# A change to a kernel

A Trainium2 kernel in raw Bass. Each change is traced through the code before it is run; then its result is given, and at the end why.

## The inputs

From the reference program:

~~~python
D_MODEL = 2048
BATCH = 1
SEQ = 256
DEPTH = 1
CHUNK = 64
N_BRANCH = 4
BRANCH_WIDTH = D_MODEL // 2
POOL_WIDTH = BRANCH_WIDTH
POOL_WINDOWS = (2, 4, 8, 16)
POOL_GROUP = POOL_WIDTH // len(POOL_WINDOWS)
SSD_INNER = BRANCH_WIDTH
SSD_HEADDIM = 64
SSD_HEADS = SSD_INNER // SSD_HEADDIM
SSD_STATE = 128
SSD_GROUPS = 4
SSD_HPG = SSD_HEADS // SSD_GROUPS
SSD_CONV = 4
SSD_CONV_DIM = SSD_INNER + 2 * SSD_GROUPS * SSD_STATE
SSD_NORM_GROUPS = SSD_GROUPS
HGRN_KDIM = 128
HGRN_HEADS = BRANCH_WIDTH // HGRN_KDIM
HGRN_VDIM = BRANCH_WIDTH // HGRN_HEADS
HGRN_KEY_WIDTH = HGRN_HEADS * HGRN_KDIM
HGRN_VAL_WIDTH = HGRN_HEADS * HGRN_VDIM
MEM_TOKENS = 256
MEM_HEADS = 4
MEM_WIDTH = BRANCH_WIDTH
MEM_HEAD_DIM = MEM_WIDTH // MEM_HEADS
IN_SPLITS = (POOL_WIDTH, SSD_INNER, SSD_CONV_DIM, SSD_HEADS,
             HGRN_KEY_WIDTH, HGRN_KEY_WIDTH, HGRN_VAL_WIDTH, HGRN_VAL_WIDTH,
             MEM_WIDTH, N_BRANCH * D_MODEL)
IN_COLS = sum(IN_SPLITS)
N_EXPERTS = 64
~~~

The reference program's inputs, by name, type and shape:

~~~text
x: float32 [1, 256, 2048]
mem: float32 [1, 256, 2048]
w_in: float32 [1, 2048, 17424]
conv_w: float32 [1, 4, 2048]
conv_b: float32 [1, 2048]
dt_bias: float32 [1, 16]
a_log: float32 [1, 16]
d_skip: float32 [1, 16]
ssd_norm: float32 [1, 1024]
pool_w: float32 [1, 4, 256, 256]
pool_scale: float32 [1, 1024]
hgrn_lb: float32 [1, 1024]
hgrn_norm: float32 [1, 128]
w_mem_kv: float32 [1, 2048, 2048]
w_branch: float32 [1, 4, 1024, 2048]
w_o: float32 [1, 2048, 2048]
ln1_g: float32 [1, 2048]
ln1_b: float32 [1, 2048]
w_router: float32 [1, 2048, 64]
router_bias: float32 [1, 64]
w_exp_gate: float32 [1, 64, 2048, 256]
w_exp_up: float32 [1, 64, 2048, 256]
w_exp_down: float32 [1, 64, 256, 2048]
w_sh_gate: float32 [1, 2048, 256]
w_sh_up: float32 [1, 2048, 256]
w_sh_down: float32 [1, 256, 2048]
ln2_g: float32 [1, 2048]
ln2_b: float32 [1, 2048]
~~~

## The kernel

This version passes the check below. Parts that the changes do not touch are left out, as marked.

~~~python
import concourse.bass as bass
from concourse import mybir
from concourse.alu_op_type import AluOpType as ALU
f32 = mybir.dt.float32
f32r = mybir.dt.float32r
i32 = mybir.dt.int32
u8 = mybir.dt.uint8
ACT = mybir.ActivationFunctionType
AX = mybir.AxisListType
P = 128
D = 2048
S = 256
TT = S // P
KT = D // P
# ... lines 15 to 21 stand in the diff
N_X = 4
N_KV = 16
N_P0 = N_X + N_KV
N_M0 = N_P0 + PARTS * UP
N_O0 = N_M0 + DBLK * UM
N_S0 = N_O0 + 2 * DBLK
N_D0 = N_S0 + 4
N_UNITS = N_D0 + 2
START = 1
RAW, SPLIT = 3, 2
# ... lines 32 to 42 left out
def build_trunk(nc, units, params, hnorm, wdt, dtb, alog, poolm, poolw, xtok, lnp, wrt, rbias, wgu, wd, out):
# ... lines 44 to 46 left out
    xhi = at("xhi", 0, [P, KT, S], f32r)
    xlo = at("xlo", 16, [P, KT, S], f32r)
# ... lines 49 to 52 left out
    later = at("later", 88.5, [P, P])
    upto = at("upto", 89, [P, P])
    before = at("before", 89.5, [P, P])
    ones = at("ones", 90, [P, P])
# ... lines 57 to 63 left out
    small = at("small", 94.25, [P, 16, 8])
    kT = at("kT", 96, [P, 8, S])
    vmem = at("vmem", 104, [P, TT, 4 * UC])
    yT = at("yT", 112, [P, 4, 8, S])
# ... lines 68 to 79 left out
    poolwt = tmp("poolwt", [P, 2, UC])
    upool = tmp("upool", [P, TT, UC])
    dpool = tmp("dpool", [P, 2, S])
    qm = tmp("qm", [P, 2, S])
    vm = tmp("vm", [P, 2, UC])
    prob = tmp("prob", [P, TT, S])
# ... lines 86 to 101 left out
    ta = tmp("ta", [P, 3, 4, P])
# ... lines 103 to 114 left out
    yhi = [at(f"yhi{n}", o, [P, UK, S], f32r) for n, o in enumerate((96, 144, 160, 176))]
    ylo = [at(f"ylo{n}", o + 8, [P, UK, S], f32r) for n, o in enumerate((96, 144, 160, 176))]
    ghi = at("merged_hi", 112, [P, KT, S], f32r)
    glo = at("merged_lo", 128, [P, KT, S], f32r)
    sig = at("sig", 192, [P, 4, 2 * S])
    macc = at("macc", 200, [P, 2 * S])
# ... lines 121 to 164 left out
    bank = [nc.alloc_psum_tensor(f"bank{b}", [P, 512], f32) for b in range(8)]
# ... lines 166 to 168 left out
    hi_done, lo_done, unit_used = sem("hi_done"), sem("lo_done"), sem("unit_used")
# ... lines 170 to 173 left out
    def cnt(i, per, k):
        return i * per + k
    def half_count(p, h):
        return p * UP + (N_KV + 2 * h)
    def dense(pe, n, u, out_bank, act_hi, act_lo, kofs, first, last, tokens_stationary):
        hi, lo = whi[u % SPLIT], wlo[u % SPLIT]
        pe.wait_ge(lo_done, n + 1)
        m = None
        for t in range(2):
            for k in range(UK):
                wh, wl = (w[:, k * UC:(k + 1) * UC] for w in (hi, lo))
                xh, xl = act_hi[:, kofs + k, :], act_lo[:, kofs + k, :]
                for j, (w, x) in enumerate(((wh, xh), (wh, xl), (wl, xh))):
                    if tokens_stationary:
                        lhsT, rhs = x[:, t * P:(t + 1) * P], w
                    else:
                        lhsT, rhs = w[:, t * P:(t + 1) * P], x
                    m = nc.tensor.matmul(out_bank[:, t * UC:(t + 1) * UC], lhsT, rhs,
                                         start=first and t == 0 and k == 0 and j == 0,
                                         stop=last and k == UK - 1 and j == 2, skip_group_check=True)
        m.then_inc(unit_used, 1)
        return m
# ... lines 196 to 206 left out
    mg = {n: sem("merge_" + n) for n in "y_hi y_lo gate_ok mul_ok block_ok ch".split()}
    og = {n: sem("out_" + n) for n in
# ... lines 209 to 217 left out
    def unit_wait(i, per, b, u):
        assert (b + u) % RAW == (b + u) % RAW and per % RAW == 0
        return (i * (per // RAW) + (b + u) // RAW + 1) * 16
# ... lines 221 to 223 left out
    def _(sp):
# ... lines 225 to 231 left out
        with sp.Fori(1, N_UNITS // RAW) as r:
            for u in range(RAW):
                sp.wait_ge(hi_done, r * RAW + (u + 1 - RAW))
                sp.wait_ge(lo_done, r * RAW + (u + 1 - RAW))
                sp.dma_start(raw[u][:, :], units[r * RAW + u]).then_inc(raw_full[u], 16)
# ... lines 237 to 253 left out
        for t in range(TT):
            sp.wait_ge(og["scaled_ok"], TT + t + 1)
# ... lines 256 to 262 left out
    def _(pool):
# ... lines 264 to 288 left out
        link(nc.gpsimd.affine_select(out=glt[:, :, :], in_=glt[:, :, :], compare_op=ALU.is_gt, fill=0.0, base=0,
                                     pattern=[[1, GROUPS], [-1, GROUPS]], channel_multiplier=0))
        assert chain[0] == N_CONST
        with pool.Fori(0, PARTS) as p:
            pool.wait_ge(s["cx_ps"], p + START)
# ... lines 294 to 299 stand in the diff
        for t in range(TT):
            pool.dma_start(htok[:, t, :], xtok[t * P:(t + 1) * P, :]).then_inc(og["x_in"], 16)
        pool.dma_start(wrt_raw[:, :, :], wrt).then_inc(og["w_in"], 16)
        pool.dma_start(lng[0][:, :], lnp[0].partition_broadcast(P)).then_inc(og["ln_in"], 16)
        pool.dma_start(lnb[0][:, :], lnp[1].partition_broadcast(P)).then_inc(og["ln_in"], 16)
        pool.wait_ge(unit_used, N_UNITS - N_X)
# ... lines 306 to 308 left out
    def _(pe):
        pe.wait_ge(lo_done, N_X)
        pe.wait_ge(const_ok, N_CONST)
        pe.wait_ge(dt_w, 2)
        for t in range(TT):
            for k in range(KT):
                for j, (x, w) in enumerate(((xhi, wdt_hi), (xlo, wdt_hi), (xhi, wdt_lo))):
                    m = nc.tensor.matmul(bank[7][:, 16 * t:16 * t + 16], x[:, k, t * P:(t + 1) * P], w[:, k, :],
                                         start=k == 0 and j == 0, stop=k == KT - 1 and j == 2)
        m.then_inc(dt_ps, 1)
        for h in range(NH):
            if h >= 3:
                pe.wait_ge(mem_read, h - 2)
            for j in range(2):
# ... lines 323 to 342 stand in the diff
                        pe.wait_ge(s["lev_ok"], cnt(p, 17, 1))
                    elif h == 7:
                        pe.wait_ge(s["up_ok"], cnt(p, 2, 1))
                    elif h == 8:
                        pe.wait_ge(s["up_ok"], cnt(p, 2, 2))
                m = dense(pe, p * UP + n, n, bank[h % 3], xhi, xlo, UK * j, j == 0, j == 1, h in (POOL, VAL))
            def mm(o, a, b, start=True, stop=True, **kw):
                return nc.tensor.matmul(o, a, b, start=start, stop=stop, **kw)
            def level(l):
# ... lines 352 to 354 left out
                pe.wait_ge(s["lev_ok"], cnt(p, 17, 2 * l + 1))
                for h in range(2):
                    if l < LEVELS - 1:
                        for t in range(TT):
                            sl = slice(t * P, (t + 1) * P)
                            m = mm(bank[6][:, (2 * h + t) * P:(2 * h + t + 1) * P], kk[:, h, sl], qq[:, h, sl])
# ... lines 361 to 379 stand in the diff
            for c in range(2):
                for t in range(TT):
# ... lines 382 to 411 stand in the diff
                                            prob[:, t, mt * P:(mt + 1) * P], ident[:, :])
            m.then_inc(s["pt_ps"], 1)
            half(5, 0)
            level(2)
            half(5, 1)
# ... lines 417 to 422 stand in the diff
                           mt == 0, mt == 1)
            m.then_inc(s["cx_ps"], 1)
            half(6, 0)
            level(4)
            half(6, 1)
            level(5)
            pe.wait_ge(s["xc_ok"], cnt(p, 2, 1))
# ... lines 430 to 436 left out
            pe.wait_ge(s["xc_ok"], cnt(p, 2, 2))
            pe.wait_ge(s["cx_ok"], p + 1)
            mm(bank[3][:, 0:S], cv[:, 2, 0:P], cv[:, 3, :])
            mm(bank[3][:, S:S + P], cv[:, 2, P:S], cv[:, 3, P:S]).then_inc(s["cb_ps"], 1)
            half(7, 1)
            level(7)
# ... lines 443 to 448 stand in the diff
                for (l, terms) in ((0, ((0, 0),)), (1, ((0, 1), (1, 2)))):
                    for i, (t, b) in enumerate(terms):
                        for r in range(2):
                            h = 2 * c + r
                            m = mm(bank[5][64 * r:64 * r + 64, c * S + l * P:c * S + (l + 1) * P],
# ... lines 454 to 456 left out
            pe.wait_ge(s["vh_ok"], p + 1 + START)
            pe.wait_ge(s["lev_ok"], cnt(p, 17, 17))
            for h in range(2):
                vs = [vh[:, t, h * P:(h + 1) * P] for t in range(TT)]
                mm(bank[7][:, h * S:h * S + P], vs[0], att[:, 2 * h, :])
# ... lines 462 to 501 stand in the diff
            if k2 == 0:
                pe.wait_ge(og["scaled_ok"], TT)
            if k2 >= 4:
                pe.wait_ge(og["lo_ok"], k2 - 3)
            for j in range(2):
# ... lines 507 to 509 left out
            mi.then_inc(og["tr_ps"], 1)
        pe.wait_ge(og["lo_ok"], KT // 2)
        pe.wait_ge(og["wlo_ok"], 1)
# ... lines 513 to 532 left out
        nc.tensor.matmul(bank[7][:, 2 * E:3 * E], ones[:, :], sel[:, 1, :], start=False, stop=True).then_inc(rt["rk_ps"], 1)
# ... lines 534 to 550 left out
        pe.sem_inc(unit_used, 2)
# ... lines 552 to 613 left out
    def _(act):
        for n in range(N_X):
            dst = (xhi, mhi)[n // 2]
            act.wait_ge(raw_full[n % RAW], (n // RAW + 1) * 16)
            nc.scalar.activation(dst[:, UK * (n % 2):UK * (n % 2) + UK, :].rearrange("p k t -> p (k t)"),
                                 raw[n % RAW][:, :], ACT.Copy).then_inc(hi_done, 1)
        act.wait_ge(dt_in, 16)
        nc.scalar.activation(wdt_hi[:, :, :].rearrange("p k t -> p (k t)"), wdt_raw[:, :], ACT.Copy).then_inc(dt_w, 1)
        def hi(n, u, count):
            act.wait_ge(raw_full[u % RAW], count)
            act.wait_ge(unit_used, n - N_X - SPLIT + 1)
            nc.scalar.activation(whi[u % SPLIT][:, :], raw[u % RAW][:, :], ACT.Copy).then_inc(hi_done, 1)
        def hi_first(n):
            act.wait_ge(raw_full[n % RAW], (n // RAW + 1) * 16)
            nc.scalar.activation(whi[n % SPLIT][:, :], raw[n % RAW][:, :], ACT.Copy).then_inc(hi_done, 1)
# ... lines 629 to 631 left out
        nc.scalar.activation(dts[:, 7, :], aneg[:, :], ACT.Exp).then_inc(dt_a, 1)
        act.wait_ge(dt_e, 1)
        nc.scalar.activation(dts[:, 2, :], dts[:, 1, :], ACT.Exp).then_inc(dt_l, 1)
# ... lines 635 to 637 left out
        nc.scalar.activation(small[:, 1, :], small[:, 0, :], ACT.Exp).then_inc(lb_x, 1)
        for h in range(NH):
            if h > 0:
                for j in range(2):
                    n = N_X + 2 * h + j
                    hi(n, n, (n // RAW + 1) * 16)
            act.wait_ge(unit_used, 2 * h + 2)
            if h < 4:
                o = kT[:, 2 * h:2 * h + 2, :]
# ... lines 647 to 660 stand in the diff
                    act.wait_ge(s["yp_ps"], p + START)
# ... lines 662 to 682 stand in the diff
                    nc.scalar.activation(fr[:, :, :], b3(2), ACT.Exp).then_inc(s["f_exp"], 1)
# ... lines 684 to 690 stand in the diff
                    act.wait_ge(unit_used, half_count(p, 4))
                    act.wait_ge(s["oss_ps"], p + START)
                    nc.scalar.activation(th[:, :, :], b3(0), ACT.Tanh, scale=0.5).then_inc(s["qt_ok"], 1)
                if u == 10:
                    act.wait_ge(unit_used, half_count(p, 5))
                    act.wait_ge(s["cv_ok"], 2 * p + START)
                    act.wait_ge(upz, 1)
                    nc.scalar.activation(up[:, 0:2, 3:3 + S], b3(1), ACT.Copy).then_inc(s["up_ok"], 1)
                    act.wait_ge(s["pt_ps"], p + 1 + START)
                    act.wait_ge(s["cx_ps"], p + START)
                    nc.scalar.activation(probT[:, :, :], b3(4), ACT.Copy).then_inc(s["pt_ok"], 1)
                if u == 12:
                    act.wait_ge(unit_used, half_count(p, 6))
                    nc.scalar.activation(up[:, 2:4, 3:3 + S], b3(2), ACT.Copy).then_inc(s["up_ok"], 1)
                    act.wait_ge(s["cv_ok"], cnt(p, 2, 1) + START)
                    act.wait_ge(s["yss_ps"], p + START)
                    nc.scalar.activation(tc[:, 0:2, :], cv[:, 0:2, :], ACT.Tanh, scale=0.5).then_inc(s["tc_ok"], 1)
                    act.wait_ge(s["cx_ps"], p + 1 + START)
                    nc.scalar.activation(yT[:, 3, bass.ts(p, 2), :], b3(3), ACT.Copy).then_inc(s["cx_ok"], 1)
                if u == 14:
                    act.wait_ge(unit_used, half_count(p, 7))
                    act.wait_ge(s["lev_ok"], cnt(p, 17, 1))
                    nc.scalar.activation(th[:, :, :], b3(0), ACT.Tanh, scale=0.5).then_inc(s["gt_ok"], 1)
                    act.wait_ge(s["cv_ok"], cnt(p, 2, 2) + START)
                    nc.scalar.activation(tc[:, 2:4, :], cv[:, 2:4, :], ACT.Tanh, scale=0.5).then_inc(s["tc_ok"], 1)
                if u == 16:
                    act.wait_ge(unit_used, half_count(p, 8))
                    act.wait_ge(s["o_ps"], p + START)
                    nc.scalar.activation(vh[:, :, :], b3(1), ACT.Copy).then_inc(s["vh_ok"], 1)
                if u == 17:
                    act.wait_ge(s["x_ps"], p + 1 + START)
                    nc.scalar.activation(attx[:, :, :], bank[6][:, 0:2 * P].rearrange("p (h l) -> p h l", h=2), ACT.Copy)\
                        .then_inc(s["x_ok"], 1)
# ... lines 724 to 731 stand in the diff
                    nc.scalar.activation(rh, rh, ACT.Sqrt).then_inc(s["osd_ok"], 1)
                    act.wait_ge(s["yvar_ok"], p + 1)
# ... lines 734 to 760 stand in the diff
                nc.scalar.activation(bnr[:, t, 1:2], bnr[:, t, 0:1], ACT.Sqrt).then_inc(og["sd_ok"], 1)
            for t in range(TT):
                v = (htok, acc)[k][:, t, :]
                act.wait_ge(og["ln_ch"], k * TT + t + 1)
                nc.scalar.activation(v, v, ACT.Identity, scale=bnr[:, t, 2:3], bias=bnr[:, t, 3:4]).then_inc(og["nrm_ok"], 1)
        act.wait_ge(og["w_in"], 32)
        nc.scalar.activation(wrt_st[:, :, 0:E], wrt_raw[:, :, :], ACT.Copy).then_inc(og["whi_ok"], 1)
        norm_part(0)
        for k2 in range(KT // 2):
            act.wait_ge(og["tr_ps"], k2 + 1)
            nc.scalar.activation(xhi[:, 2 * k2:2 * k2 + 2, :], bank[3 + k2 % 4][:, :].rearrange("p (k t) -> p k t", k=2),
                                 ACT.Copy).then_inc(og["hi_ok"], 1)
# ... lines 773 to 775 left out
        nc.scalar.activation(rsum[:, :], bank[7][:, 0:S], ACT.Copy).then_inc(rt["sum_ok"], 1)
# ... lines 777 to 779 left out
        nc.scalar.activation(score[:, :, :], bank[7][:, S:S + TT * E].rearrange("p (t e) -> p t e", t=TT), ACT.Exp,
                             scale=-1.0).then_inc(rt["exp_ok"], 1)
        for n in (N_D0, N_D0 + 1):
            hi(n, n, (n // RAW + 1) * 16)
        act.wait_ge(unit_used, N_D0 - 2 - N_X)
        nc.scalar.activation(sth[:, :], bank[0][:, :], ACT.Tanh, scale=0.5).then_inc(sh["th_ok"], 1)
        act.wait_ge(sh["a_ok"], 1)
        nc.scalar.activation(shi[:, :, :], sact[:, :].rearrange("p (c t) -> p c t", c=2), ACT.Copy).then_inc(sh["hi_ok"], 1)
        act.wait_ge(rt["rounds_ok"], 1)
        n_rounds = act.value_load(rounds[0:1, 0:1], min_val=1, max_val=4)
        with act.Fori(0, n_rounds) as b:
            def gathered(g, gu):
                act.wait_ge(ex["gu_free"], gu * 4 + 4)
                for k4 in (0, 2):
                    act.wait_ge(ex["ga_ps"], b * (4 * PAIRS + 4) + (g * 4 + k4 + 1) + START)
                    nc.scalar.activation(xg[:, 4 * k4:4 * k4 + 4, :], bank[0][:, :].rearrange("p (k s) -> p k s", k=4),
                                         ACT.Copy).then_inc(ex["xg_act"], 1)
            gathered(0, b * PAIRS)
            with act.Fori(0, PAIRS) as pair:
                it = b * PAIRS + pair
                act.wait_ge(ex["gu_free"], it * 4 + 8)
                nc.scalar.activation(eth[:, :], bank[3][:, 0:FE], ACT.Tanh, scale=0.5).then_inc(ex["th_ok"], 1)
# ... lines 802 to 807 left out
                act.wait_ge(ex["sc_ps"], b * (8 * PAIRS + 8) + (pair * 8 + 8))
# ... lines 809 to 816 left out
    def _(dve):
        V = nc.vector
        def lo(u, n, dst=None, src_hi=None):
            dve.wait_ge(hi_done, n + 1)
            V.tensor_tensor(wlo[u % SPLIT][:, :], raw[u % RAW][:, :], whi[u % SPLIT][:, :].bitcast(f32),
                            ALU.subtract).then_inc(lo_done, 1)
# ... lines 823 to 829 left out
        V.tensor_tensor(wdt_lo[:, :, :].rearrange("p k t -> p (k t)"), wdt_raw[:, :],
                        wdt_hi[:, :, :].rearrange("p k t -> p (k t)").bitcast(f32), ALU.subtract).then_inc(dt_w, 1)
# ... lines 832 to 871 left out
        V.tensor_tensor(t0, lbs, lbs, ALU.subtract).then_inc(lb_e, 1)
# ... lines 873 to 880 left out
        link(V.tensor_tensor(v, v, aa, ALU.mult))
        link(V.tensor_scalar(ad[:, :, :].rearrange("p t h -> p (t h)"), v, -1.0, None, ALU.mult))
        for n in range(N_X + 2, N_P0):
            lo(n, n)
        dve.wait_ge(unit_used, 2 * NH)
# ... lines 886 to 891 stand in the diff
                c[0] += 1
                ins.then_inc(s["vch"], 1)
                dve.wait_ge(s["vch"], cnt(p, VC, c[0]))
            def b3(b):
                return bank[b][:, :].rearrange("p (t c) -> p t c", t=2)
            def par_of(j):
                return prm[:, j:j + 1]
            def conv(i):
                step(V.tensor_scalar(cv[:, i, :], up[:, i, 3:3 + S], par_of(4 * i + 3), par_of(16 + i), ALU.mult, ALU.add))
                for j in range(2, -1, -1):
# ... lines 902 to 905 left out
                    else:
                        ins.then_inc(s["cv_ok"], 1)
                        dve.wait_ge(s["cv_ok"], cnt(p, 2, 1 + i // 2) + START)
            def lev_step(ins, k):
                ins.then_inc(s["lev_ok"], 1)
                dve.wait_ge(s["lev_ok"], cnt(p, 17, k))
            def level_out(l):
                if l == 0:
                    dve.wait_ge(s["o_ps"], p + START)
                dve.wait_ge(s["lev_ps"], cnt(p, LEVELS - 1, l + 1))
# ... lines 916 to 931 left out
                    .then_inc(s["lev_ok"], 1)
                if l < LEVELS - 2:
                    step(V.tensor_tensor(blk[l][:, :].rearrange("p (b o) -> p b o", o=1), t[:, :, 0:1], t[:, :, 1:2],
                                         ALU.mult))
# ... lines 936 to 945 stand in the diff
                    for b, t, msk in ((0, 0, True), (2, 0, False), (1, 1, True)):
                        a_b = ad[:, t:t + 1, bass.ts(p, 4)].rearrange("p o h -> p h o").broadcast_to([P, 4, P])
                        if msk:
                            ins = V.tensor_tensor(ta[:, b, :, :], a_b, upto[:, :].unsqueeze(1).broadcast_to([P, 4, P]),
                                                  ALU.mult)
                        else:
                            ins = V.tensor_copy(ta[:, b, :, :], a_b)
# ... lines 953 to 965 stand in the diff
                    step(V.tensor_scalar(fr[:, :, :], fr[:, :, :], 1.0, None, ALU.add))
                    step(V.reciprocal(fr[:, :, :], fr[:, :, :]))
                    for h in range(2):
                        step(V.tensor_scalar(fr[:, h, :], fr[:, h, :], par_of(24 + h), None, ALU.mult))
                    step(V.tensor_scalar(fgate[:, :], flat(fr), -1.0, 1.0, ALU.mult, ALU.add))
# ... lines 971 to 973 left out
                if u == 8:
# ... lines 975 to 977 left out
                    V.tensor_scalar(prob[:, 1, :], prob[:, 1, :], small[:, 3, 1:2], None, ALU.mult).then_inc(s["pn_ok"], 1)
# ... lines 979 to 982 left out
                if u == 11:
                    dve.wait_ge(s["up_ok"], cnt(p, 2, 1))
# ... lines 985 to 987 left out
                if u == 13:
                    dve.wait_ge(s["up_ok"], cnt(p, 2, 2))
                    conv(2)
                    dve.wait_ge(s["tc_ok"], cnt(p, 2, 1))
# ... lines 992 to 995 left out
                if u == 15:
                    dve.wait_ge(s["tc_ok"], cnt(p, 2, 2))
# ... lines 998 to 1000 left out
                    V.scalar_tensor_tensor(gs[:, :, :], th[:, :, :], 1.0, b3(0), ALU.add, ALU.mult).then_inc(s["gs_ok"], 1)
                if u == 16:
                    dve.wait_ge(s["xtp_ps"], p + 1)
                    for t in range(TT):
                        V.tensor_tensor(xt[:, t, :].rearrange("p (h c) -> p h c", h=4),
                                        bank[4][:, t * UC:(t + 1) * UC].rearrange("p (h c) -> p h c", h=4),
                                        hdt[:, t:t + 1, bass.ts(p, 4)].rearrange("p o h -> p h o").broadcast_to([P, 4, 64]),
                                        ALU.mult).then_inc(s["xt_ok"], 1)
                if u == 17:
                    dve.wait_ge(s["cb_ps"], p + 1)
                    V.tensor_tensor(cbm[:, :, :], bank[3][:, 0:3 * P].rearrange("p (b l) -> p b l", b=3), quart[:, :, :],
                                    ALU.mult).then_inc(s["cb_ok"], 1)
                    dve.wait_ge(s["cb_ok"], p + 1)
# ... lines 1014 to 1020 stand in the diff
                                                    ALU.mult, ALU.add))
                    dve.wait_ge(s["tz_ok"], p + 1)
# ... lines 1023 to 1032 stand in the diff
                    V.scalar_tensor_tensor(yT[:, 2, bass.ts(p, 2), :], rh.rearrange("p (a b) -> p a b", a=2), 0.5,
                                           gs[:, :, :], ALU.mult, ALU.mult).then_inc(s["yh_ok"], 1)
                    dve.wait_ge(s["ysd_ok"], p + 1)
                    step(V.reciprocal(rs[:, :], rs[:, :]))
                    for j in range(2):
                        V.scalar_tensor_tensor(yT[:, 1, p * 2 + j, :], yss[:, j, :], par_of(22 + j), rs[:, :],
                                               ALU.mult, ALU.mult).then_inc(s["ys_ok"], 1)
# ... lines 1040 to 1059 stand in the diff
                    if n == 0:
                        dve.wait_ge(mg["block_ok"], b + START)
                    dst = macc if n == 0 else mtmp
                    V.scalar_tensor_tensor(dst[:, :], sig[:, n, :], 1.0, bank[2 * n + 1][:, :], ALU.add, ALU.mult)\
                        .then_inc(mg["mul_ok"], 1)
# ... lines 1065 to 1095 stand in the diff
            ins.then_inc(rt["ch"], 1)
            dve.wait_ge(rt["ch"], lch[0])
        def norm_stats(k):
            src = (htok, acc)[k]
            if k == 0:
                dve.wait_ge(og["res_ok"], DBLK + START)
            for t in range(TT):
# ... lines 1103 to 1105 left out
                V.tensor_scalar(bnr[:, t, 0:1], bna[:, t, 1:2], EPS, None, ALU.add).then_inc(og["stats_ok"], 1)
            for t in range(TT):
                dve.wait_ge(og["sd_ok"], k * TT + t + 1)
                lstep(V.reciprocal(bnr[:, t, 2:3], bnr[:, t, 1:2]))
                V.scalar_tensor_tensor(bnr[:, t, 3:4], bna[:, t, 0:1], -1.0, bnr[:, t, 2:3], ALU.mult, ALU.mult)\
                    .then_inc(og["ln_ch"], 1)
        def norm_scale(k):
            src = (htok, acc)[k]
            for t in range(TT):
                dve.wait_ge(og["nrm_ok"], k * TT + t + 1)
                lstep(V.tensor_tensor(src[:, t, :], src[:, t, :], lng[k][:, :], ALU.mult))
                V.tensor_tensor(src[:, t, :], src[:, t, :], lnb[k][:, :], ALU.add).then_inc(og["scaled_ok"], 1)
        norm_stats(0)
        dve.wait_ge(og["whi_ok"], 1)
        V.tensor_tensor(wrt_st[:, :, E:2 * E], wrt_raw[:, :, :], wrt_st[:, :, 0:E].bitcast(f32), ALU.subtract)\
            .then_inc(og["wlo_ok"], 1)
        lstep(V.tensor_tensor(stack_id[:, :], ident[:, 0:E], ident[:, E:2 * E], ALU.add))
        dve.wait_ge(og["ln_in"], 32)
        norm_scale(0)
        for k2 in range(KT // 2):
            dve.wait_ge(og["hi_ok"], k2 + 1)
            sl = slice(2 * k2, 2 * k2 + 2)
            V.tensor_tensor(xlo[:, sl, :], bank[3 + k2 % 4][:, :].rearrange("p (k t) -> p k t", k=2),
                            xhi[:, sl, :].bitcast(f32), ALU.subtract).then_inc(og["lo_ok"], 1)
        for n in (N_S0, N_S0 + 1):
            lo(n, n)
        dve.wait_ge(og["scaled_ok"], TT)
# ... lines 1133 to 1135 left out
        dve.wait_ge(og["w_in"], 32)
# ... lines 1137 to 1198 left out
        with dve.Fori(0, n_rounds) as b:
# ... lines 1200 to 1210 left out
            def add_out(i):
                for t in range(TT):
                    for c in range(4):
                        dve.wait_ge(ex["sc_ps"], b * (8 * PAIRS + 8) + (i * 8 + 4 * t + c + 1))
# ... lines 1215 to 1246 left out
            dve.wait_ge(ex["sc_ps"], b * (8 * PAIRS + 8) + (8 * PAIRS + 8))
            V.tensor_scalar(rank[:, :, :], rank[:, :, :], float(CAP), None, ALU.subtract).then_inc(ex["round_end"], 1)
# ... lines 1249 to 1258 left out
def kernel(**inputs):
# ... lines 1260 to 1264 left out
    W = PARTS * UC
    o_pool, o_z, o_xbc = 0, W, 2 * W
    o_dt = 4 * W
    o_q, o_f, o_i, o_g, o_mem, o_gate = (o_dt + 16 + W * j for j in range(6))
    units = _columns(v["x"][0].T) + _columns(v["mem"][0].T)
# ... lines 1270 to 1276 stand in the diff
        for o in (o_g, o_i, o_z):
            units += _columns(w_in[:, o + p * UC:o + (p + 1) * UC])
    for b in range(DBLK):
        for n in range(4):
            units += _columns(w_in[:, o_gate + n * D + b * UC:o_gate + n * D + (b + 1) * UC])
            units += _columns(w_branch[n][:, b * UC:(b + 1) * UC])
    for b in range(DBLK):
# ... lines 1284 to 1331 left out
~~~

## The check

Each version is built for the chip and then run in the instruction-level simulator with its race detector on. The run must end, and the outputs must be finite and agree with the reference within bounds. A version can fail by a data race, a semaphore race, a deadlock, NaN or inf, wrong values, a read of memory that it has not written, or a refusal by the build. The simulator fills memory that was never written with NaN and refuses most reads of bytes that still belong to an earlier tile.

## Change 1, to the kernel above

~~~diff
--- before.py
+++ after.py
@@ -15,7 +15,7 @@
 PARTS = 4
 UK, UC = 8, 256
 HALVES = 9
-POOL, QMEM, FGT, QRY, XS, BC, OGATE, VAL, ZG = range(HALVES)
+QMEM, POOL, FGT, QRY, XS, BC, OGATE, VAL, ZG = range(HALVES)
 UP = 2 * HALVES
 DBLK = D // UC
 UM = 12
@@ -294,6 +294,20 @@
             pool.wait_ge(mem_read, NH)
             pool.wait_ge(unit_used, 2 * NH)
             nc.gpsimd.tensor_copy(vm[:, :, :], vmem[:, :, bass.ts(p, UC)]).then_inc(s["vm_ok"], 1)
+        for n in range(4):
+            if n == 0:
+                pool.wait_ge(s["yp_ok"], 2 * PARTS)
+                pool.wait_ge(s["sc_ps"], PARTS + START)
+                pool.wait_ge(s["vm_ok"], PARTS)
+            if n == 1:
+                pool.wait_ge(s["ys_ok"], 2 * PARTS + START)
+                pool.wait_ge(s["yh_ok"], PARTS + START)
+                pool.wait_ge(s["cx_ok"], PARTS)
+                pool.wait_ge(s["yss_ps"], PARTS + START)
+            nc.gpsimd.tensor_copy(yhi[n][:, :, :], yT[:, n, :, :]).then_inc(mg["y_hi"], 1)
+            pool.wait_ge(mg["y_hi"], n + 1)
+            nc.gpsimd.tensor_tensor(ylo[n][:, :, :], yT[:, n, :, :], yhi[n][:, :, :].bitcast(f32), ALU.subtract)\
+                .then_inc(mg["y_lo"], 1)
         pool.dma_start(rbias_t[:, :], rbias.partition_broadcast(P)).then_inc(og["w_in"], 16)
         pool.wait_ge(mg["block_ok"], DBLK + START)
         pool.wait_ge(unit_used, N_O0 - N_X)
@@ -323,20 +337,22 @@
                 n = N_X + 2 * h + j
                 m = dense(pe, n, n, bank[h % 3], mhi, mlo, UK * j, j == 0, j == 1, h >= 4)
         pe.wait_ge(mem_read, NH)
+        for j in range(2):
+            dense(pe, N_P0 + j, N_P0 + j, bank[0], xhi, xlo, UK * j, j == 0, j == 1, False)
         with pe.Fori(0, PARTS) as p:
             def half(h, j):
                 n = N_P0 + 2 * h + j
                 if j == 0:
-                    if h == 0:
-                        pe.wait_ge(s["gs_ok"], p + START)
+                    if h == HALVES:
+                        pe.wait_ge(s["gs_ok"], p + 1 + START)
                     elif h == 1:
                         pe.wait_ge(s["vh_ok"], p + START)
                     elif h == 2:
                         pe.wait_ge(s["y1_ok"], p + START)
                     elif h == 3:
+                        pe.wait_ge(s["qm_ok"], p + 1)
+                    elif h == 4:
                         pe.wait_ge(s["u_ok"], p + 1)
-                    elif h == 4:
-                        pe.wait_ge(s["qm_ok"], p + 1)
                     elif h == 5:
                         pe.wait_ge(s["f_exp"], p + 1)
                     elif h == 6:
@@ -361,19 +377,9 @@
                     else:
                         m = mm(bank[6][:, h * P:(h + 1) * P], kk[:, h, 0:P], qq[:, h, P:S])
                 m.then_inc(s["lev_ps"] if l < LEVELS - 1 else s["x_ps"], 1)
-            half(0, 0)
-            half(0, 1)
-            pe.wait_ge(s["ta_ok"], 3 * p + 3)
-            pe.wait_ge(s["y1_ok"], p + START)
-            mm(bank[5][:, :], later[:, :], ta[:, 0, :, :].rearrange("p h l -> p (h l)")).then_inc(s["dec_ps"], 1)
             half(1, 0)
-            pe.wait_ge(s["dec_ok"], cnt(p, 3, 1))
-            mm(bank[5][:, :], later[:, :], ta[:, 1, :, :].rearrange("p h l -> p (h l)")).then_inc(s["dec_ps"], 1)
             half(1, 1)
-            pe.wait_ge(s["dec_ok"], cnt(p, 3, 2))
-            mm(bank[5][:, :], later[:, :], ta[:, 2, :, :].rearrange("p h l -> p (h l)"), stop=False)
-            mm(bank[5][:, :], ones[:, :], ta[:, 1, :, :].rearrange("p h l -> p (h l)"), start=False)\
-                .then_inc(s["dec_ps"], 1)
+            half(2, 0)
             pe.wait_ge(s["u_ok"], p + 1)
             pe.wait_ge(s["pmix_in"], (p + 1) * 16)
             pe.wait_ge(s["yh_ok"], p + START)
@@ -382,30 +388,37 @@
                     m = mm(bank[3][:, c * S:(c + 1) * S], upool[:, t, c * P:(c + 1) * P], poolmix[:, t, :],
                            t == 0, t == TT - 1)
             m.then_inc(s["dp_ps"], 1)
-            half(2, 0)
+            pe.wait_ge(s["ta_ok"], 3 * p + 3)
+            pe.wait_ge(s["y1_ok"], p + START)
+            mm(bank[5][:, :], later[:, :], ta[:, 0, :, :].rearrange("p h l -> p (h l)")).then_inc(s["dec_ps"], 1)
             half(2, 1)
+            pe.wait_ge(s["dec_ok"], cnt(p, 3, 1))
+            mm(bank[5][:, :], later[:, :], ta[:, 1, :, :].rearrange("p h l -> p (h l)")).then_inc(s["dec_ps"], 1)
+            pe.wait_ge(s["qm_ok"], p + 1)
+            pe.wait_ge(s["ys_ok"], 2 * p + START)
+            for t in range(TT):
+                for k in range(2):
+                    m = mm(bank[4][:, t * S:(t + 1) * S], qm[:, k, t * P:(t + 1) * P], kT[:, p * 2 + k, :],
+                           k == 0, k == 1)
+            m.then_inc(s["sc_ps"], 1)
             pe.wait_ge(s["dp_ok"], p + 1)
             pe.wait_ge(s["pw_in"], (p + 1) * 16)
-            pe.wait_ge(s["ys_ok"], 2 * p + START)
             for c in range(2):
                 for k in range(2):
-                    m = mm(bank[4][:, c * S:(c + 1) * S], poolwt[:, k, c * P:(c + 1) * P], dpool[:, k, :],
+                    m = mm(bank[3][:, c * S:(c + 1) * S], poolwt[:, k, c * P:(c + 1) * P], dpool[:, k, :],
                            k == 0, k == 1)
             m.then_inc(s["yp_ps"], 1)
-            pe.wait_ge(s["qm_ok"], p + 1)
-            for t in range(TT):
-                for k in range(2):
-                    m = mm(bank[3][:, t * S:(t + 1) * S], qm[:, k, t * P:(t + 1) * P], kT[:, p * 2 + k, :],
-                           k == 0, k == 1)
-            m.then_inc(s["sc_ps"], 1)
             half(3, 0)
+            pe.wait_ge(s["dec_ok"], cnt(p, 3, 2))
+            mm(bank[5][:, :], later[:, :], ta[:, 2, :, :].rearrange("p h l -> p (h l)"), stop=False)
+            mm(bank[5][:, :], ones[:, :], ta[:, 1, :, :].rearrange("p h l -> p (h l)"), start=False)\
+                .then_inc(s["dec_ps"], 1)
             half(3, 1)
             half(4, 0)
             level(0)
             half(4, 1)
             level(1)
             pe.wait_ge(s["pn_ok"], p + 1)
-            pe.wait_ge(s["yp_ok"], 2 * p + 2)
             for mt in range(2):
                 for t in range(TT):
                     m = nc.tensor.transpose(bank[4][:, mt * S + t * P:mt * S + (t + 1) * P],
@@ -417,6 +430,7 @@
             level(3)
             pe.wait_ge(s["pt_ok"], p + 1)
             pe.wait_ge(s["vm_ok"], p + 1)
+            pe.wait_ge(s["yp_ok"], 2 * p + 2)
             for c in range(2):
                 for mt in range(2):
                     m = mm(bank[3][:, c * S:(c + 1) * S], vm[:, mt, c * P:(c + 1) * P], probT[:, mt, :],
@@ -443,6 +457,7 @@
             half(8, 0)
             level(8)
             half(8, 1)
+            half(HALVES, 0)
             pe.wait_ge(s["g_ok"], p + 1)
             pe.wait_ge(s["xt_ok"], 2 * p + 2)
             for c in range(2):
@@ -462,40 +477,54 @@
                 mm(bank[7][:, h * S + P:(h + 1) * S], vs[1], att[:, 2 * h + 1, :], stop=False)
                 m = mm(bank[7][:, h * S + P:(h + 1) * S], vs[0], attx[:, h, :], start=False)
             m.then_inc(s["o_ps"], 1)
+            half(HALVES, 1)
             pe.wait_ge(s["osq_ok"], p + 1)
             pe.wait_ge(s["cb_ok"], p + 1)
             mm(bank[3][:, :], ones[:, :], osq).then_inc(s["oss_ps"], 1)
             pe.wait_ge(s["ysq_ok"], p + 1)
             mm(bank[4][:, 0:S], ones[:, :], tc[:, 0, :], stop=False)
             mm(bank[4][:, 0:S], ones[:, :], tc[:, 1, :], start=False).then_inc(s["yss_ps"], 1)
-        pe.wait_ge(s["ys_ok"], 2 * PARTS + START)
-        pe.wait_ge(s["yh_ok"], PARTS + START)
-        pe.wait_ge(s["yp_ok"], 2 * PARTS)
-        pe.wait_ge(s["cx_ok"], PARTS)
-        pe.wait_ge(mg["y_lo"], 4)
-        with pe.Fori(0, DBLK) as b:
-            for n in range(4):
-                for j in range(2):
-                    u = 3 * n + j
-                    if n == 0 and j == 0:
-                        pe.wait_ge(mg["gate_ok"], b * 4 + START)
-                    dense(pe, b * UM + (N_M0 + u), N_M0 + u, bank[2 * n], xhi, xlo, UK * j, j == 0, j == 1, False)
-                if n == 0:
+        def merge_block(b, units_to):
+            for u in range(2, units_to):
+                n, j = u // 3, u % 3
+                if u == 2:
+                    pe.wait_ge(s["vh_ok"], PARTS + START)
+                if u == 3:
+                    pe.wait_ge(s["y1_ok"], PARTS + START)
+                    pe.wait_ge(mg["gate_ok"], b * 4 + START)
+                if u == 5:
+                    pe.wait_ge(s["ys_ok"], 2 * PARTS + START)
+                    pe.wait_ge(s["yh_ok"], PARTS + START)
                     pe.wait_ge(mg["mul_ok"], b * 4 + START)
-                u = 3 * n + 2
-                dense(pe, b * UM + (N_M0 + u), N_M0 + u, bank[2 * n + 1], yhi[n], ylo[n], 0, True, True, False)
-        pe.wait_ge(mg["block_ok"], DBLK + START)
+                if u == 11:
+                    pe.wait_ge(mg["mul_ok"], b * 4 + 1 + START)
+                if u == UM:
+                    pe.wait_ge(mg["gate_ok"], b * 4 + 1 + START)
+                if j < 2:
+                    dense(pe, b * UM + (N_M0 + u), N_M0 + u, bank[2 * n % 8], xhi, xlo, UK * j, j == 0, j == 1, False)
+                else:
+                    pe.wait_ge(mg["y_lo"], n + 1)
+                    dense(pe, b * UM + (N_M0 + u), N_M0 + u, bank[2 * n + 1], yhi[n], ylo[n], 0, True, True, False)
+        with pe.Fori(0, DBLK - 1) as b:
+            merge_block(b, UM + 2)
+        merge_block(DBLK - 1, UM)
+        pe.wait_ge(mg["block_ok"], DBLK // 2 + START)
         pe.wait_ge(mg["gate_ok"], 4 * DBLK + START)
         def out_half(i, c, u0):
             for j in range(2):
+                if j == 1:
+                    pe.wait_ge(mg["block_ok"], DBLK + START)
                 dense(pe, i + (N_O0 + u0 + j), N_O0 + u0 + j, bank[u0 // 2 % 3], ghi, glo, UK * j, j == 0, j == 1, True)
         with pe.Fori(0, 2) as r3:
             for c in range(3):
-                if c == 0:
+                if c == 1:
                     pe.wait_ge(og["res_ok"], r3 * 3 + START)
+                if c == 2:
+                    pe.wait_ge(og["res_ok"], r3 * 3 + 1 + START)
                 out_half(r3 * 6, c, 2 * c)
-        pe.wait_ge(og["res_ok"], 6 + START)
         for c in range(2):
+            if c == 1:
+                pe.wait_ge(og["res_ok"], 6 + START)
             out_half(12, c, 2 * c)
         for k2 in range(KT // 2):
             b = bank[3 + k2 % 4]
@@ -647,14 +676,16 @@
             else:
                 o = vmem[:, :, (h - 4) * UC:(h - 3) * UC]
             nc.scalar.activation(o, bank[h % 3][:, :].rearrange("p (t c) -> p t c", t=2), ACT.Copy).then_inc(mem_read, 1)
+        for n in range(N_P0, N_P0 + 3):
+            hi(n, n, (n // RAW + 1) * 16)
         with act.Fori(0, PARTS) as p:
             def b3(b):
                 return bank[b][:, :].rearrange("p (t c) -> p t c", t=2)
-            for u in range(UP + 1):
-                if u < UP:
+            for u in range(2, UP + 3):
+                if u > 2:
                     n = N_P0 + u
                     hi(p * UP + n, n, unit_wait(p, UP, N_P0, u))
-                if u == 0:
+                if u == 2:
                     act.wait_ge(s["dp_ps"], p + START)
                     act.wait_ge(unit_used, 2 * NH)
                     act.dma_start(poolmix[:, :, :], poolm[p]).then_inc(s["pmix_in"], 16)
@@ -662,21 +693,22 @@
                     act.dma_start(poolwt[:, :, :], poolw[p]).then_inc(s["pw_in"], 16)
                 if u == 2:
                     act.wait_ge(unit_used, half_count(p, 1))
+                    act.wait_ge(s["sc_ps"], p + START)
+                    nc.scalar.activation(qm[:, :, :], b3(0), ACT.Copy).then_inc(s["qm_ok"], 1)
+                if u == 4:
+                    act.wait_ge(unit_used, half_count(p, 2))
                     act.wait_ge(s["dp_ps"], p + START)
-                    nc.scalar.activation(upool[:, :, :], b3(0), ACT.Copy).then_inc(s["u_ok"], 1)
-                if 2 <= u < 5:
-                    b = (0, 2, 1)[u - 2]
-                    act.wait_ge(s["dec_ps"], cnt(p, 3, u - 1) + START)
+                    nc.scalar.activation(upool[:, :, :], b3(1), ACT.Copy).then_inc(s["u_ok"], 1)
+                if u == 5:
+                    act.wait_ge(s["dp_ps"], p + 1 + START)
+                    act.wait_ge(s["yp_ps"], p + START)
+                    nc.scalar.activation(dpool[:, :, :], b3(3), ACT.Copy).then_inc(s["dp_ok"], 1)
+                if 5 <= u < 8:
+                    b = (0, 2, 1)[u - 5]
+                    act.wait_ge(s["dec_ps"], cnt(p, 3, u - 4) + START)
                     act.wait_ge(s["y_ps"], p + START)
                     nc.scalar.activation(dec[:, b, :, :], bank[5][:, :].rearrange("p (h l) -> p h l", h=4), ACT.Exp)\
                         .then_inc(s["dec_ok"], 1)
-                if u == 4:
-                    act.wait_ge(unit_used, half_count(p, 2))
-                    act.wait_ge(s["sc_ps"], p + START)
-                    nc.scalar.activation(qm[:, :, :], b3(1), ACT.Copy).then_inc(s["qm_ok"], 1)
-                    act.wait_ge(s["dp_ps"], p + 1 + START)
-                    act.wait_ge(s["yp_ps"], p + START)
-                    nc.scalar.activation(dpool[:, :, :], b3(3), ACT.Copy).then_inc(s["dp_ok"], 1)
                 if u == 6:
                     act.wait_ge(unit_used, half_count(p, 3))
                     act.wait_ge(s["kk_ok"], p + START)
@@ -684,7 +716,7 @@
                     act.wait_ge(s["nmx_ok"], p + 1)
                     act.wait_ge(s["pt_ps"], p + START)
                     for t in range(TT):
-                        nc.scalar.activation(prob[:, t, :], bank[3][:, t * S:(t + 1) * S], ACT.Exp,
+                        nc.scalar.activation(prob[:, t, :], bank[4][:, t * S:(t + 1) * S], ACT.Exp,
                                              bias=small[:, 1, t:t + 1], scale=UC ** -0.5,
                                              accum_out=small[:, 2, t:t + 1]).then_inc(s["p_ok"], 1)
                 if u == 8:
@@ -724,8 +756,10 @@
                 if u == 18:
                     act.wait_ge(unit_used, half_count(p, 9))
                     nc.scalar.activation(zs[:, :, :], b3(2), ACT.Tanh, scale=0.5).then_inc(s["tz_ok"], 1)
+                if u == 19:
                     act.wait_ge(s["o_ps"], p + 1 + START)
                     nc.scalar.activation(osq, bank[7][:, :], ACT.Square).then_inc(s["osq_ok"], 1)
+                if u == 20:
                     act.wait_ge(s["y1_ok"], p + 1 + START)
                     nc.scalar.activation(tc[:, 0:2, :], yss[:, :, :], ACT.Square).then_inc(s["ysq_ok"], 1)
                     act.wait_ge(s["ovar_ok"], p + 1)
@@ -734,27 +768,22 @@
                     nc.scalar.activation(rs[:, :], rs[:, :], ACT.Sqrt).then_inc(s["ysd_ok"], 1)
         act.wait_ge(s["ys_ok"], 2 * PARTS + START)
         act.wait_ge(s["yh_ok"], PARTS + START)
-        act.wait_ge(s["yp_ok"], 2 * PARTS)
-        act.wait_ge(s["yss_ps"], PARTS + START)
-        for n in range(4):
-            nc.scalar.activation(yhi[n][:, :, :], yT[:, n, :, :], ACT.Copy).then_inc(mg["y_hi"], 1)
         with act.Fori(0, DBLK) as b:
-            for u in range(UM):
+            for u in range(2, UM + 3):
                 n = N_M0 + u
-                hi(b * UM + n, n, unit_wait(b, UM, N_M0, u))
-                if u % 3 == 2:
+                if u > 2:
+                    hi(b * UM + n, n, unit_wait(b, UM, N_M0, u))
+                if u % 3 == 2 and u < UM:
                     act.wait_ge(unit_used, b * UM + (n - N_X))
                     if u == 2:
                         act.wait_ge(mg["mul_ok"], b * 4 + START)
-                        act.wait_ge(mg["y_lo"], 4)
                     nc.scalar.activation(sig[:, u // 3, :], bank[2 * (u // 3)][:, :], ACT.Tanh, scale=0.5)\
                         .then_inc(mg["gate_ok"], 1)
         with act.Fori(0, 2) as r:
-            for u in range(6):
+            for u in range(3, 9):
                 hi(r * 6 + (N_O0 + u), N_O0 + u, unit_wait(r, 6, N_O0, u))
-        for u in range(12, 16):
-            n = N_O0 + u
-            hi(n, n, (n // RAW + 1) * 16)
+        n = N_O0 + 15
+        hi(n, n, (n // RAW + 1) * 16)
         def norm_part(k):
             for t in range(TT):
                 act.wait_ge(og["stats_ok"], k * TT + t + 1)
@@ -886,6 +915,8 @@
         link(V.memset(up[:, :, 0:3], 0.0))
         V.memset(small[:, :, :], 0.0).then_inc(upz, 1)
         dve.wait_ge(upz, 1)
+        for n in range(N_P0, N_P0 + 4):
+            lo(n, n)
         with dve.Fori(0, PARTS) as p:
             c = [0]
             def step(ins):
@@ -936,10 +967,10 @@
                 dve.wait_ge(s["lev_ok"], cnt(p, 17, 2 * l + 3))
             def flat(t):
                 return t[:, :, :].rearrange("p a b -> p (a b)")
-            for u in range(UP + 1):
-                if u < UP:
+            for u in range(3, UP + 4):
+                if u > 3:
                     lo(N_P0 + u, p * UP + (N_P0 + u))
-                if u == 0:
+                if u == 3:
                     dve.wait_ge(s["ys_ok"], 2 * p + START)
                     step(V.tensor_copy(prm[:, :], par[:, p, :]))
                     dve.wait_ge(s["dec_ps"], 3 * p + START)
@@ -953,13 +984,13 @@
                         ins.then_inc(s["ta_ok"], 1)
                 if u == 6:
                     dve.wait_ge(s["sc_ps"], p + 1 + START)
-                    step(V.tensor_reduce(small[:, 0, 0:2], b3(3), AX.X, ALU.max))
+                    step(V.tensor_reduce(small[:, 0, 0:2], b3(4), AX.X, ALU.max))
                     dve.wait_ge(s["p_ok"], 2 * p + START)
                     V.tensor_scalar(small[:, 1, 0:2], small[:, 0, 0:2], -(UC ** -0.5), None, ALU.mult)\
                         .then_inc(s["nmx_ok"], 1)
                     dve.wait_ge(s["yp_ps"], p + 1 + START)
                     for j in range(2):
-                        V.tensor_scalar(yT[:, 0, p * 2 + j, :], bank[4][:, j * S:(j + 1) * S], par_of(20 + j), None,
+                        V.tensor_scalar(yT[:, 0, p * 2 + j, :], bank[3][:, j * S:(j + 1) * S], par_of(20 + j), None,
                                         ALU.mult).then_inc(s["yp_ok"], 1)
                 if u == 7:
                     dve.wait_ge(s["f_exp"], p + 1)
@@ -1014,7 +1045,7 @@
                     dve.wait_ge(s["dec_ok"], 3 * p + 3)
                     V.tensor_tensor(dec[:, :, :, :], dec[:, :, :, :],
                                     cbm[:, :, :].unsqueeze(2).broadcast_to([P, 3, 4, P]), ALU.mult).then_inc(s["g_ok"], 1)
-                if u == 18:
+                if u == 19:
                     dve.wait_ge(s["y_ps"], p + 1 + START)
                     for j in range(2):
                         step(V.scalar_tensor_tensor(yss[:, j, :], cv[:, j, :], par_of(26 + j), bank[5][:, j * S:(j + 1) * S],
@@ -1023,10 +1054,12 @@
                     step(V.scalar_tensor_tensor(zs[:, :, :], zs[:, :, :], 1.0, b3(2), ALU.add, ALU.mult))
                     V.scalar_tensor_tensor(yss[:, :, :], yss[:, :, :], 0.5, zs[:, :, :], ALU.mult, ALU.mult)\
                         .then_inc(s["y1_ok"], 1)
+                if u == 20:
                     dve.wait_ge(s["oss_ps"], p + 1 + START)
                     V.tensor_scalar(rh, bank[3][:, :], 1.0 / P, EPS, ALU.mult, ALU.add).then_inc(s["ovar_ok"], 1)
                     dve.wait_ge(s["yss_ps"], p + 1 + START)
                     V.tensor_scalar(rs[:, :], bank[4][:, 0:S], 1.0 / UC, EPS, ALU.mult, ALU.add).then_inc(s["yvar_ok"], 1)
+                if u == 21:
                     dve.wait_ge(s["osd_ok"], p + 1)
                     step(V.reciprocal(rh, rh))
                     step(V.scalar_tensor_tensor(rh, bank[7][:, :], hnw[:, 0:1], rh, ALU.mult, ALU.mult))
@@ -1040,20 +1073,17 @@
             assert c[0] == VC, c[0]
         dve.wait_ge(s["ys_ok"], 2 * PARTS + START)
         dve.wait_ge(s["cx_ok"], PARTS)
-        for n in range(4):
-            dve.wait_ge(mg["y_hi"], n + 1)
-            V.tensor_tensor(ylo[n][:, :, :], yT[:, n, :, :], yhi[n][:, :, :].bitcast(f32), ALU.subtract).then_inc(mg["y_lo"], 1)
-        dve.wait_ge(mg["y_lo"], 4)
+        dve.wait_ge(s["yss_ps"], PARTS + START)
         with dve.Fori(0, DBLK) as b:
             c = [0]
             def mstep(ins):
                 c[0] += 1
                 ins.then_inc(mg["ch"], 1)
                 dve.wait_ge(mg["ch"], b * 5 + c[0])
-            for u in range(UM + 1):
-                if u < UM:
+            for u in range(3, UM + 4):
+                if u > 3:
                     lo(N_M0 + u, b * UM + (N_M0 + u))
-                if u % 3 == 0 and u > 0:
+                if u % 3 == 0 and u <= UM:
                     n = u // 3 - 1
                     dve.wait_ge(mg["gate_ok"], b * 4 + (n + 1) + START)
                     dve.wait_ge(unit_used, b * UM + (N_M0 + u - N_X))
@@ -1065,31 +1095,29 @@
                     dve.wait_ge(mg["mul_ok"], b * 4 + (n + 1) + START)
                     if n > 0:
                         mstep(V.tensor_tensor(macc[:, :], macc[:, :], mtmp[:, :], ALU.add))
-            acc3 = macc[:, :].rearrange("p (c t) -> p c t", c=2)
-            gh, gl = ghi[:, bass.ts(b, 2), :], glo[:, bass.ts(b, 2), :]
-            mstep(V.tensor_scalar(gh, acc3, 0.5, None, ALU.mult))
-            mstep(V.tensor_scalar(macc[:, :], macc[:, :], 0.5, None, ALU.mult))
-            V.tensor_tensor(gl, acc3, gh.bitcast(f32), ALU.subtract).then_inc(mg["block_ok"], 1)
+                if u == UM:
+                    dve.wait_ge(mg["y_lo"], 4)
+                    acc3 = macc[:, :].rearrange("p (c t) -> p c t", c=2)
+                    gh, gl = ghi[:, bass.ts(b, 2), :], glo[:, bass.ts(b, 2), :]
+                    mstep(V.tensor_scalar(gh, acc3, 0.5, None, ALU.mult))
+                    mstep(V.tensor_scalar(macc[:, :], macc[:, :], 0.5, None, ALU.mult))
+                    V.tensor_tensor(gl, acc3, gh.bitcast(f32), ALU.subtract).then_inc(mg["block_ok"], 1)
             assert c[0] == 5
         def residual(cnt_used, cols, k):
             dve.wait_ge(unit_used, cnt_used)
             hs = htok[:, :, cols]
             V.scalar_tensor_tensor(hs, hs, ALPHA, bank[k % 3][:, :].rearrange("p (t c) -> p t c", t=TT), ALU.mult,
                                    ALU.add).then_inc(og["res_ok"], 1)
+        dve.wait_ge(og["x_in"], 16 * TT)
         with dve.Fori(0, 2) as r:
-            for u in range(7):
-                if u < 6:
+            for u in range(3, 10):
+                if u > 3:
                     lo(N_O0 + u, r * 6 + (N_O0 + u))
-                if u % 2 == 0 and u > 0:
-                    if u == 2:
-                        dve.wait_ge(og["x_in"], 16 * TT)
-                    residual(r * 6 + (N_O0 + u - N_X), bass.ds(r * (3 * UC) + (u // 2 - 1) * UC, UC), u // 2 - 1)
-        for u in range(12, 17):
-            n = N_O0 + u
-            if u < 16:
-                lo(n, n)
-            if u % 2 == 0 and u > 12:
-                residual(n - N_X, slice((u // 2 - 1) * UC, u // 2 * UC), u // 2 - 1)
+                if u in (3, 4, 6):
+                    k = (3, 4, 6).index(u)
+                    residual(r * 6 + (N_O0 + 2 * k + 2 - N_X), bass.ds(r * (3 * UC) + k * UC, UC), k)
+        for k in range(6, 8):
+            residual(N_O0 + 2 * k + 2 - N_X, slice(k * UC, (k + 1) * UC), k)
         lch = [0]
         def lstep(ins):
             lch[0] += 1
@@ -1270,7 +1298,7 @@
     for c in range(2 * PARTS):
         units += _columns(v["w_mem_kv"][0][:, c * UC:(c + 1) * UC])
     for p in range(PARTS):
-        for o in (o_pool, o_mem, o_f, o_q, o_xbc):
+        for o in (o_mem, o_pool, o_f, o_q, o_xbc):
             units += _columns(w_in[:, o + p * UC:o + (p + 1) * UC])
         o_b, o_c = o_xbc + W + p * P, o_xbc + W + W // 2 + p * P
         units += _columns(np.concatenate([w_in[:, o_b:o_b + P], w_in[:, o_c:o_c + P]], axis=1))
~~~

### Trace

1. Hunks in order.
- Half order: QMEM is 0, POOL is 1. The kernel's unit list matches, with `o_mem, o_pool`.
- Pool: yhi/ylo split moved here, on `mg["y_hi"]` and `mg["y_lo"]`.
- PE: half 0 of part 0 goes before the loop; later ones become `half(HALVES, j)` at the end of a part; bank[3] and bank[4] swap between scores and pool output; dec matmuls move later.
- PE merge: `merge_block` runs u from 2 to UM+1, in the last block only to UM-1, then the out halves, with finer waits on `block_ok` and `res_ok`.
- ACT: hi runs ahead by 3 units (loops start at u=2); evacuations are moved; the yhi copies are removed.
- DVE: lo runs ahead by 4 units (loops start at u=3); the tail of a part is split over u=19, 20 and 21; the ylo split is removed; merge and residual loops shift.

2. Constants. UP=18, N_P0=20, N_M0=92, N_O0=188, N_S0=204. START is 1, so waits for `p + START` on started semaphores pass at once at p=0.

3. Half order. POOL=1 keeps `h in (POOL, VAL)` true for h=1 and 7. `half(HALVES, j)` gives bank[9 % 3]=bank[0] with tokens not stationary. For p=3 its units are 20+54+18=92 and 93, that is N_M0 and N_M0+1, the gate of merge branch 0, whose bank is also 0. Consistent.

4. Banks of the halves. h=3 overwrites bank[0] after `qm_ok` p+1, h=4 overwrites bank[1] after `u_ok` p+1, and `half(HALVES, 0)` overwrites bank[0] after `gs_ok` p+1+START, the DVE's last read of OGATE. Each matches the reader of its bank.

5. Does the swap of bank[3] and bank[4] leave a reader unordered? Scores go to bank[4] after `ys_ok` 2p+START, later on DVE than its read of the yss sum in bank[4]. The transposes into bank[4] wait `pn_ok`, which follows the exp that reads the scores. Pool output goes to bank[3] after `dp_ok`, and cx into bank[3] now waits `yp_ok` 2p+2. The DVE reads were renamed to `b3(4)` and `bank[3]`. Ordered.

6. First part, can PE, ACT and DVE advance?
- ACT u=2 waits half_count(0,1)=18, met by the two dense calls before the loop, and gives `qm_ok`.
- ACT u=4 gives `u_ok`, which the dp matmuls need; they follow half(2,0) on unit 4, whose hi and lo come at u=4.
- ACT u=5 reads dp, then dec 1. PE issues dec 1 before half(2,1), so no circle.
- Dec 3 comes after half(3,0), unit 6; ACT takes it at u=7, and hi(7) needs only unit 5 used.
- DVE u=6 waits `sc_ps` and `yp_ps`, both issued before half(3,0).

7. End of a part.
- half(9,0), unit 18: hi(18) needs unit 16 used, and DVE u=17 waits `cb_ps`, issued earlier.
- half(9,1), unit 19: lo(19) opens DVE u=19, before that step waits `y_ps`.
- ACT u=19 gives `osq_ok`, and u=20 gives `ysq_ok` after DVE u=19's `y1_ok`. DVE u=20 takes `oss_ps` and `yss_ps`; ACT u=20 then takes the square roots.
- Every wait up to DVE u=20 can be met.

8. DVE u=21 for p<3. The step opens with `lo(N_P0 + u, p * UP + (N_P0 + u))`, which is unit 3 of the next part. For p=0 that is unit 41, and it waits `hi_done` 42. ACT reaches that hi at u=3 of part 1, after u=2, whose printed waits ask for earlier counts of `dp_ps`, `yp_ps` and `sc_ps` and for half(9,1). None needs DVE u=21. Parts 0 to 2 pass the printed waits.

9. DVE u=21 for p=3. Who supplies its hi?
- DVE: n = 3*18 + 20 + 21 = 95 = N_M0+3. `lo` begins with `dve.wait_ge(hi_done, n + 1)`, so it needs `hi_done` >= 96.
- ACT: hi before the loop covers 20, 21, 22; the loop is `range(2, UP + 3)` with `if u > 2`, so u runs 3 to 20. At p=3, u=20 the unit is 54+20+20=94. `hi_done` then stands at 95.
- ACT's next instructions are the kept lines `act.wait_ge(s["ys_ok"], 2 * PARTS + START)`, that is 9, and `yh_ok` >= 5. Only then comes the merge loop, whose u=3 performs hi of unit 95.
- `ys_ok` is incremented twice per part, inside DVE's `if u == 21:` block, after the `lo` of the same u. At p=3 before that block it is 1 + 6 = 7. `yh_ok` also comes from that block.
- So DVE waits for `hi_done` 96 from ACT, while ACT waits for `ys_ok` 9 from DVE, and that increment stands behind DVE's wait. The queues issue in program order, so neither moves.

10. Could another increment break the circle? Every printed increment of `hi_done` is on ACT, one per unit: 4 for x and mem, then hi or hi_first for each unit. It carries no START offset, since PE waits the sibling `lo_done` at exactly N_X. A surplus would let lo read whi before it is written. The left-out ACT lines 629 to 631 precede the parts and hold the hi work of the first units; the count must be 20 before N_P0. No escape.

11. The other engines at that point. Pool has split branch 0 (`yp_ok` 8, `sc_ps` 5, `vm_ok` 4 are met), then waits `ys_ok` 9 at n=1. PE runs unit 94 into bank[1] with `y_lo` 1, then stops at unit 95 on `lo_done` 96. SP cannot supply `hi_done`. All engines stand still.

12. Correctness of the rest, briefly. yhi0/ylo0 cover kT and vmem, and pool waits `sc_ps` and `vm_ok` for their readers. ghi and glo cover yT, and DVE waits `y_lo` 4 before writing them. Merge u=12 writes bank[0] after `gate_ok` 4b+1+START, and u=2 of the next block writes bank[1] after the u=11 wait on `mul_ok` 4b+1+START. out_half j=0 reads only k 0 to 7, blocks 0 to 3, with `block_ok` 5. The GpSimd copies touch SBUF only, as the Trainium skill's PSUM page requires of that engine.

13. Weighing. No unordered access was found in the printed lines before the end of part 3. The circle at unit 95 holds on every schedule: hi's lead of 3 and lo's lead of 4 put lo of N_M0+3 ahead of the `ys_ok` increments, while ACT's wait before the merge was kept ahead of the matching hi. The forecast is a hang at the border between parts and merge.

Verdict before the run: it deadlocks (chance of passing: 3 in 100).

### Result

The version deadlocked.

~~~text
DeadlockException: Deadlock detected!
simulate(): machine quiescent with 42 timeline(s) still parked — deadlock:
  core 0 I-218: parked on SemWait { wait: SyncWait { sync_type: semaphore, id: 103, ant_name: Some("hi_done"), wait_mode: sem_ge_reg, wait_value: None, wait_reg: Some("SP_tmp_195") }, receive_overhead_ns: 0 }
  core 0 I-2727: parked on SemWait { wait: SyncWait { sync_type: semaphore, id: 104, ant_name: Some("lo_done"), wait_mode: sem_ge_reg, wait_value: None, wait_reg: Some("PE_tmp_2724") }, receive_overhead_ns: 29 }
~~~

## Trying a fix

Step 9 found it: SP waits on `hi_done` and PE on `lo_done` (values in registers) because unit 95 is never split. The `ys_ok` and `yh_ok` increments under the added `if u == 21:` can be put before that `lo`. Moving them keeps ACT's waits guarding `sig`.

~~~diff
--- before.py
+++ after.py
@@ -1060,5 +1060,4 @@
                     dve.wait_ge(s["yss_ps"], p + 1 + START)
                     V.tensor_scalar(rs[:, :], bank[4][:, 0:S], 1.0 / UC, EPS, ALU.mult, ALU.add).then_inc(s["yvar_ok"], 1)
-                if u == 21:
                     dve.wait_ge(s["osd_ok"], p + 1)
                     step(V.reciprocal(rh, rh))
~~~

The tail now ends u=20, whose `osd_ok` and `ysd_ok` come from ACT's u=20 without unit 95. DVE then raises `ys_ok` to 9, ACT performs hi of 95, and DVE's u=21 takes only its lo. The `VC` count and the leads stay. The merge and output borders have no ACT wait of this kind. The remaining risk is a hidden race over overlapping temporaries or in the merge, which the deadlock kept from running. Chance of passing: 80 in 100.

The patched version passed the check.

The pass confirms that the tail's increments can precede `lo` of unit 95 and that no second fault lay behind, in the simulator only, as the patched version was not run on a chip. It cures the circle and keeps both leads. What it gives up is that in parts 0 to 2 `lo` of the next part's unit 3 no longer precedes the tail. Moving that `lo` below the tail inside `u`=21 would issue the same DVE instructions in the same order, so it is the same fix written otherwise. That ACT's waits guard `sig` rests on where the temporaries lie, which lines left out decide.

## Why change 1 failed

The rule is that an engine's queue issues in order, so a wait holds back every increment behind it; the Trainium skill's PSUM page calls the ScalarE and VectorE queues strict FIFO. Before the change both engines ended part 3 with unit 91, so no `lo` reached past ACT's border waits. A chip would be expected to hang too: the page on debugging hangs names unsatisfiable semaphore waits as a cause. Not run there.

The trace in hindsight. Step 9 decided it, and its counts recount. Step 10 leaned on left-out ACT lines, guessing what they hold; its count of 20 before `N_P0` is an inference that agrees with the printed loops. Step 11's stop of PE on `lo_done` agrees with the message. The passing run supports, for the simulator only, the bank, overlay and merge waits of steps 4, 5 and 12, which the patched version leaves as they were. Step 13 names no second fault, and none showed.

To carry over. When a software-pipelined conversion is shifted by different leads on two engines, run the last trip before each phase border: the producer must be able to issue the unit that the consumer's lead reaches before it waits on anything the consumer does after that unit.
